# A change to a kernel

A Trainium2 kernel in raw Bass. Each change is traced through the code before it is run; then its result is given, and at the end why.

## The inputs

From the reference program:

~~~python
D_MODEL = 1024
BATCH = 1
SEQ = 128
DEPTH = 2
DEC_BATCH = 1
DEC_SEQ = 512
PAST_LEN = 128
GRID_W = 64
EPS = 1e-6
ROPE_BASE = 10000.0
Q_BLOCK = 128
N_BRANCH = 4
BRANCH_W = D_MODEL // 4
NA_HEADS = 4
NA_HEAD_DIM = 64
NA_KH = 8
NA_KW = 16
MLA_HEADS = 4
MLA_NOPE = 64
MLA_ROPE = 32
MLA_V = 64
MLA_Q_RANK = 384
MLA_KV_RANK = 256
DF_HEADS = 4
DF_HD = 32
DF_V = 64
SSM_HEADS = 4
SSM_P = 64
SSM_GROUPS = 2
SSM_N = 64
SSM_CONV = 3
SSM_CHUNK = 128
SSM_CONV_DIM = SSM_HEADS * SSM_P + 2 * SSM_GROUPS * SSM_N
N_EXPERTS = 16
EXPERT_FF = 1024
CAP_FACTOR = 2
IN_WIDTHS = (NA_HEADS * NA_HEAD_DIM, NA_HEADS * NA_HEAD_DIM, NA_HEADS * NA_HEAD_DIM,
             MLA_Q_RANK, MLA_KV_RANK, MLA_ROPE,
             DF_HEADS * 2 * DF_HD, DF_HEADS * 2 * DF_HD, DF_HEADS * DF_V,
             SSM_HEADS * SSM_P, SSM_HEADS * SSM_P, SSM_GROUPS * SSM_N, SSM_GROUPS * SSM_N, 2 * SSM_HEADS,
             N_BRANCH * D_MODEL)
IN_WIDTH = sum(IN_WIDTHS)
~~~

The reference program's inputs, by name, type and shape:

~~~text
x_prompt: float32 [1, 128, 1024]
x_sample: float32 [1, 512, 1024]
cache_na_k: float32 [1, 2, 128, 4, 64]
cache_na_v: float32 [1, 2, 128, 4, 64]
cache_mla_ckv: float32 [1, 2, 128, 256]
cache_mla_krope: float32 [1, 2, 128, 32]
cache_df_k: float32 [1, 2, 128, 4, 2, 32]
cache_df_v: float32 [1, 2, 128, 4, 64]
state_ssm: float32 [1, 2, 2, 4, 64, 64]
c: float32 [1, 1024]
c_ctx: float32 [1024]
mod_w: float32 [2, 1024, 6144]
mod_b: float32 [2, 6144]
norm1_g: float32 [2, 1024]
norm2_g: float32 [2, 1024]
w_in: float32 [2, 1024, 7080]
na_rel_bias: float32 [2, 4, 15, 31]
mla_q_norm_g: float32 [2, 384]
mla_kv_norm_g: float32 [2, 256]
mla_w_uq: float32 [2, 384, 384]
mla_w_ukv: float32 [2, 256, 512]
df_lambda: float32 [2, 4, 32]
df_subln_g: float32 [2, 64]
ssm_conv_w: float32 [2, 3, 512]
ssm_conv_b: float32 [2, 512]
ssm_dt_bias: float32 [2, 2, 4]
ssm_a_log: float32 [2, 2, 4]
ssm_d: float32 [2, 4]
ssm_norm_g: float32 [2, 256]
w_branch: float32 [2, 4, 256, 1024]
w_out: float32 [2, 1024, 1024]
router_w: float32 [2, 1024, 16]
exp_w_gate: float32 [2, 16, 1024, 1024]
exp_w_up: float32 [2, 16, 1024, 1024]
exp_w_down: float32 [2, 16, 1024, 1024]
final_norm_g: float32 [1024]
~~~

## The kernel

This version passes the check below. Parts that the changes do not touch are left out, as marked.

~~~python
import math
from contextlib import ExitStack, contextmanager
import numpy as np
import concourse.bass as bass
from concourse import mybir
F32 = mybir.dt.float32
F32R = mybir.dt.float32r
ALU = mybir.AluOpType
ACT = mybir.ActivationFunctionType
AXX = mybir.AxisListType.X
P = 128
D = 1024
KD = D // P
SAMPLE, PROMPT, CTX = 512, 128, 128
T = SAMPLE + PROMPT
NT = T // P
KEYS = SAMPLE + CTX + PROMPT
# ... lines 18 to 21 left out
EPS = 1e-6
# ... lines 23 to 25 left out
CAP_S, CAP_P = 2 * SAMPLE // NE, 2 * PROMPT // NE
# ... lines 27 to 35 left out
class Count:
    def __init__(self, sem):
        self.sem, self.n = sem, 0
    def mark(self, ins):
        self.n += 1
        ins.then_inc(self.sem, 1)
        return self.n
    def link(self, eng, ins):
        self.mark(ins)
        eng.wait_ge(self.sem, self.n)
# ... lines 46 to 92 left out
def build(nc, io):
    with ExitStack() as whole:
# ... lines 95 to 97 left out
        g["ps"] = whole.enter_context(nc.psum_tensor("ps", [P, 8, 512], F32))
# ... lines 99 to 118 left out
        for layer in range(DEPTH):
            g["tag"] = str(layer)
            with ExitStack() as heads, ExitStack() as tokens:
# ... lines 122 to 124 left out
                tensor(heads, "sz", [P, 2, T])
# ... lines 126 to 172 left out
def load_expert(sp, io, g, layer, e, matrix, half, slot):
    src = io[("exp_w_gate", "exp_w_up", "exp_w_down")[matrix]][bass.ds(layer, 1)]
    src = src[:, e:e + 1] if isinstance(e, int) else src[:, bass.ds(e, 1)]
    columns = slice(half * 512, (half + 1) * 512)
    sp.dma_start(g["expert_raw"][:, slot], src.rearrange("l e (k p) n -> p (l e k) n", p=P)[:, :, columns]).then_inc(
        g["expert_raw_loaded"][slot], 16)
class Spread:
# ... lines 180 to 193 left out
    def load_table(self, act, table=ACT.Sqrt):
        act.activation(self.tile[:, 0:1], self.g["cst"][:, C_ONE:C_ONE + 1], table)
    def sqrt(self, act):
        act.wait_ge(self.ms_ready, 1)
        act.activation(self.tile[:], self.tile[:], ACT.Sqrt).then_inc(self.root_ready, 1)
    def mean(self, v):
        v.wait_ge(self.sums_done, 1)
        v.tensor_scalar(self.tile[:], self.g["ps"][:, 6, 0:QW], 32.0 * 32.0 / D, 32.0 * 32.0 * EPS, ALU.mult, ALU.add).then_inc(self.ms_ready, 1)
    def reciprocal(self, v):
        v.wait_ge(self.root_ready, 1)
        v.reciprocal(self.tile[:], self.tile[:]).then_inc(self.rstd_ready, 1)
# ... lines 205 to 212 left out
def begin(nc, io, g):
    cond, silu, vec, x, h = g["cond"], g["silu"], g["vec"], g["x"], g["h"]
    with stage(nc, "") as (block, sem, sb):
# ... lines 216 to 222 left out
        tanh_done, chain = sem("cond_tanh_done"), Count(sem("begin_vector_chain"))
# ... lines 224 to 245 left out
        def _(pe):
# ... lines 247 to 251 left out
            pe.wait_ge(chain.sem, 3)
# ... lines 253 to 257 left out
        def _(v):
            chain.mark(v.memset(silu[:], 0.0))
            v.wait_ge(tanh_done, 1)
            chain.link(v, v.scalar_tensor_tensor(out=th2[:], in0=th[:], scalar=1.0, in1=cond[:], op0=ALU.add, op1=ALU.mult))
            chain.mark(v.tensor_scalar(silu[:, :, 0:2], th2[:], 0.5, None, ALU.mult))
# ... lines 263 to 266 left out
            norm1.reciprocal(v)
# ... lines 268 to 334 left out
def projections(nc, io, g, layer):
    ps, h, x, gain, shift = g["ps"], g["h"], g["x"], g["gs1"], g["mod"][:, 0:KD, :]
    kt, qt, v_sb, sx, sz = g["kt"], g["qt"], g["v"], g["sx"], g["sz"]
# ... lines 338 to 345 left out
    def conv(c):
        return [(sx[:, c, SX_S:SX_S + HALF], 0, HALF, 0), (sx[:, c, SX_S + HALF:SX_S + SAMPLE], HALF, SAMPLE, 1),
                (sx[:, c, SX_P:SX_P + PROMPT], SAMPLE, T, 1)]
    def plain(buf, c):
        return [(buf[:, c, :], 0, T, 0)]
    places = ([plain(qt, 0), plain(qt, 1), key(K_NA), key(K_NA + 1)] + [plain(g["cq"], c) for c in range(3)]
              + [key(K_CKV), key(K_CKV + 1), key(K_KR), plain(qt, 2), plain(qt, 3), key(K_DF), key(K_DF + 1)]
              + [conv(c) for c in range(4)] + [plain(sz, 0), plain(sz, 1)])
# ... lines 354 to 356 left out
    with stage(nc, g["tag"]) as (block, sem, sb):
# ... lines 358 to 382 left out
        def _(pe):
# ... lines 384 to 386 left out
            def feature_products(i, k):
                s, b = (i // 2) % SPLIT, 2 * (i % 4)
                cols = slice((i % 2) * P, (i % 2 + 1) * P)
# ... lines 390 to 412 left out
            for t in range(NT):
                i = FEATURE_CHUNKS + t
                b = 2 * (i % 4)
                toks = slice(t * P, (t + 1) * P)
# ... lines 417 to 445 left out
        def _(v):
            def split_lo(i):
                v.wait_ge(w_hi_ready, i + 1)
                n = width(i)
                v.tensor_tensor(wlo[:, i % SPLIT, :, 0:n], raw[:, i % RAW, :, 0:n],
                                whi[:, i % SPLIT, :, 0:n].bitcast(F32), ALU.subtract).then_inc(w_lo_ready, 1)
# ... lines 452 to 458 left out
            def first_lo(half, w_lo_done):
                v.wait_ge(first_hi_ready, half + 1)
                a = slice(half * (KD // 2), (half + 1) * (KD // 2))
# ... lines 462 to 470 left out
            split_lo(1)
            copy_out(v, 0, v.tensor_copy, copied_v, split_lo)
        @block.scalar
        def _(act):
            def split_hi(i):
                act.wait_ge(raw_loaded[i % RAW], layer * (16 * NU // RAW) + 16 * (i // RAW + 1))
                if i >= SPLIT:
                    act.wait_ge(chunk_done, 2 * (i - SPLIT + 1))
                n = width(i)
                act.activation(whi[:, i % SPLIT, :, 0:n], raw[:, i % RAW, :, 0:n], ACT.Copy).then_inc(w_hi_ready, 1)
            def first_hi(half):
                act.wait_ge(raw_loaded[0], layer * (16 * NU // RAW) + 16)
                a = slice(half * (KD // 2), (half + 1) * (KD // 2))
# ... lines 484 to 495 left out
            split_hi(1)
            copy_out(act, 1, lambda o, i: act.activation(o, i, ACT.Copy), copied_a, split_hi)
# ... lines 498 to 506 left out
def latent_heads(nc, io, g, layer):
    ps, cst, vec, kt, qt, cq = g["ps"], g["cst"], g["vec"], g["kt"], g["qt"], g["cq"]
# ... lines 509 to 512 left out
    with stage(nc, g["tag"]) as (block, sem, sb):
# ... lines 514 to 523 left out
        QS, QP = SAMPLE // 4, PROMPT // 4
# ... lines 525 to 556 left out
        def _(act):
# ... lines 558 to 564 left out
            for n in range(2):
                act.wait_ge(ms_ready, n + 1)
                act.activation(root[:, n], ms[:, n], ACT.Sqrt).then_inc(root_ready, 1)
# ... lines 568 to 613 left out
        def _(v):
# ... lines 615 to 624 left out
            for n, width in ((0, QR), (1, KVR)):
                v.wait_ge(sums_done, n + 1)
                v.tensor_scalar(ms[:, n], ps[:, 4 + n, 0:QW], 32.0 * 32.0 / width, 32.0 * 32.0 * EPS, ALU.mult, ALU.add).then_inc(ms_ready, 1)
            for n in range(2):
                v.wait_ge(root_ready, n + 1)
                v.reciprocal(rstd[:, n], root[:, n]).then_inc(rstd_ready, 1)
            v.wait_ge(spread_done, 2)
            for n, first, chunks in ((0, V_QG, 3), (1, V_KVG, 2)):
                for c in range(chunks):
                    for (a, z, ka), r in zip(SPLIT, spread(n)):
                        dst = cq[:, c, a:z] if n == 0 else kt[:, K_CKV + c, ka:ka + z - a]
                        normed.mark(v.scalar_tensor_tensor(out=quarters(dst), in0=quarters(dst), scalar=vec[:, first + c:first + c + 1],
# ... lines 637 to 644 left out
class Gates:
# ... lines 646 to 669 left out
    def split_hi(self, act, m):
        act.wait_ge(self.raw_loaded[m % 2], 16 * (m // 2 + 1))
        if m >= 3:
            c, kh = divmod(m - 3, 2)
            if kh == 0:
                act.wait_ge(self.first_used, c + 1)
            else:
                act.wait_ge(self.half_done, 2 * c + 2)
        act.activation(self.whi[:, m % 3], self.raw[:, m % 2], ACT.Copy).then_inc(self.w_hi_ready, 1)
    def split_lo(self, v, m):
        v.wait_ge(self.w_hi_ready, m + 1)
        v.tensor_tensor(self.wlo[:, m % 3], self.raw[:, m % 2], self.whi[:, m % 3].bitcast(F32), ALU.subtract).then_inc(self.w_lo_ready, 1)
    def half(self, pe, j):
        c, o = divmod(j, 2)
        toks = slice(o * self.HALF, (o + 1) * self.HALF)
# ... lines 685 to 698 left out
    def tanh(self, act, j):
        c, o = divmod(j, 2)
        act.wait_ge(self.half_done, j + 1)
        if o == 0 and c >= 3:
            act.wait_ge(self.stored[c % 3], 16 * (c // 3))
        act.activation(self.th[:, c % 3, o * self.HALF:(o + 1) * self.HALF], self.out, ACT.Tanh, scale=0.5).then_inc(self.tanh_done, 1)
ATTENTION_GATES = 20
def attention(nc, io, g, layer):
    ps, cst, vec, kt, qt, br = g["ps"], g["cst"], g["vec"], g["kt"], g["qt"], g["br"]
# ... lines 708 to 752 left out
    def out_rows(p):
        us = ends(p)
        lo = 64 * (units[us[0]]["hd"] % 2)
        return slice(0, P) if len(us) == 2 else slice(lo, lo + 64)
    out_bank, gate_bank = 6, 7
    with stage(nc, g["tag"]) as (block, sem, sb):
        biased = kt[:, K_CKV:K_CKV + 2, 0:OWN_P]
        prob, pt = g["x"][:, 0:4], g["x"][:, 4:8]
        gates = Gates(io, g, layer, "attention", sem, sb, 0, gate_bank, g["cq"])
# ... lines 762 to 777 left out
        chain = Count(sem("attention_vector_chain"))
        @block.tensor
        def _(pe):
            def score_pair(p):
# ... lines 782 to 788 left out
                qs = slice(units[two[0]]["t"] * P, (units[two[0]]["t"] + 1) * P)
# ... lines 790 to 819 left out
            for i in range(NPAIR + 2):
# ... lines 821 to 828 left out
                if i < NG:
                    gates.half(pe, i)
# ... lines 831 to 841 left out
        def _(act):
# ... lines 843 to 864 left out
            gates.split_hi(act, 0)
            gates.split_hi(act, 1)
            for i in range(NPAIR + 1):
                if i >= 1:
                    gates.tanh(act, i - 1)
# ... lines 870 to 875 left out
                if i + 2 < NG:
                    gates.split_hi(act, i + 2)
        @block.vector
        def _(v):
            lam = vec[:, V_LAM:V_LAM + 128].rearrange("p (a b d) -> p a b d", a=2, b=2)
            chain.link(v, v.tensor_tensor(lp[:], lam[:, :, 0, :], lam[:, :, 1, :], ALU.mult))
            v.tensor_reduce(ls[:], lp[:], AXX, ALU.add).then_inc(lam_sum_ready, 1)
            v.wait_ge(lam_exp_ready, 1)
            chain.link(v, v.tensor_tensor(ld[:], le[:, 1:2], le[:, 0:1], ALU.subtract))
            chain.link(v, v.tensor_tensor(neglam[:], ld[:], vec[:, V_LI:V_LI + 1], ALU.subtract))
            def add_bias(u):
# ... lines 887 to 892 left out
                chain.mark(v.scalar_tensor_tensor(
# ... lines 894 to 896 left out
            def maximum(u):
# ... lines 898 to 906 left out
                chain.link(v, v.tensor_reduce(mx[:, u % 4:u % 4 + 1], src, AXX, ALU.max))
                v.tensor_scalar(nm[:, u % 4:u % 4 + 1], mx[:, u % 4:u % 4 + 1], -1.0 if x["biased"] else -x["scale"],
                                None, ALU.mult).then_inc(neg_max_ready, 1)
            def normalise(u):
# ... lines 911 to 913 left out
                chain.link(v, v.reciprocal(r, rowsum[:, u % 4:u % 4 + 1]))
                if x["comp"] == 1:
                    chain.link(v, v.tensor_tensor(r, r, neglam[:, 0:1], ALU.mult))
# ... lines 917 to 927 left out
            gates.split_lo(v, 0)
            gates.split_lo(v, 1)
            for i in range(NPAIR + 2):
# ... lines 931 to 934 left out
                    for u in (2 * i, 2 * i + 1):
                        maximum(u)
                    for u in (2 * i, 2 * i + 1):
                        normalise(u)
                if i >= 2:
                    copy_out(i - 2)
                if i + 2 < NG:
                    gates.split_lo(v, i + 2)
def ssm(nc, io, g, layer):
    ps, cst, vec, sx, sz, br = g["ps"], g["cst"], g["vec"], g["sx"], g["sz"], g["br"]
    CW = T + 2
    steps = [step for t in range(NT - 1) for step in ((0, t), (1, NT - 2 - t))] + [(0, NT - 1), (1, NT - 1)]
    NS = len(steps)
    with stage(nc, g["tag"]) as (block, sem, sb):
        xc = sb("conv", [P, 4, CW])
        sub = sb("sub_gain", [P, 1])
        dsq, drstd, thz, y = (g["x"][:, i:i + 2] for i in (0, 2, 4, 6))
        th = sb("conv_tanh", [P, 4, CW])
        xtok = sb("conv_tok", [P, NT, 384])
        dtu, dtn, dte, dtl, dt, a8, ac, nac = (sb(n, [P, NT, 8]) for n in (
            "dt_u", "dt_n", "dt_e", "dt_l", "dt", "dt_a", "a_cum", "neg_a_cum"))
        ea = sb("exp_a", [P, 8])
        gm = sb("bc_masked", [P, NT, 2, 2, P])
        state = sb("state", [P, 2, 2, 2, 64])
        arep, seg, dec, mm = (sb(n, [P, 2, 4, P]) for n in ("a_rep", "seg", "dec", "mixing"))
        e0 = sb("exp_cum", [P, 3, 4, P])
        cts = sb("c_scaled", [P, 2, 2, P])
        wd, we = sb("w_dif", [P, 2, 4]), sb("w_exp", [P, 2, 4])
        xw = sb("x_weighted", [P, 2, 4, 64])
        ysq, yms, yroot = th[:, 0:2, 0:T], th[:, 2, 0:T], th[:, 3, 0:T]
        (state_loaded, conv_ready, conv_tanh, z_tanh, dt_arg, dt_exp, dt_one, dt_ln, conv_silu, tok_turned, tok_copied,
         a_ready, cum_done, bc_done, bc_read, rep_ready, along_done, seg_ready, dec_ready, wd_ready, w_ready, mix_ready,
         y_done, y_added, ysq_ready, ysum_done, yms_ready, yroot_ready, gated_ready, state_out) = (
            sem(n) for n in ("state_loaded", "conv_ready", "conv_tanh_done", "z_tanh_done", "dt_arg", "dt_exp", "dt_one", "dt_ln",
                             "conv_silu", "tok_turned", "tok_copied", "a_ready", "cum_done", "bc_done", "bc_read",
                             "rep_ready", "along_done", "seg_ready", "dec_ready", "wd_ready", "w_ready", "mix_ready",
                             "y_done", "y_added", "ysq_ready", "ysum_done", "yms_ready", "yroot_ready", "gated_ready", "state_out"))
        cts_ready = sem("c_scaled_ready")
        df_sq_ready, df_sums_done, df_ms_ready, df_root_ready = (
            sem(n) for n in ("df_sq_ready", "df_sums_done", "df_ms_ready", "df_root_ready"))
        df = br[:, 2]
        chain = Count(sem("ssm_vector_chain"))
        def last_col(dr):
            return P - 1 if dr == 0 else 0
        def along(s):
            return ps[:, 3 + s % 2, :].rearrange("p (a b) -> p a b", a=4)
        def bc_banks(t):
            return (3, 4) if t % 2 == 0 else (5, 6)
        def y_banks(s):
            return ((5, 6), 5) if s % 2 == 0 else ((0, 1), 0)
        def state_sums(s):
            return ps[:, y_banks(s)[1], P:P + 256]
        def tok_bank(t):
            return t % 2
        gates = Gates(io, g, layer, "ssm", sem, sb, ATTENTION_GATES, 7, sb("ssm_gate_tanh", [P, 3, T]))
        NG = 2 * (4 * KD - ATTENTION_GATES)
        EARLY = 3
        def gate_slots(s):
            first = EARLY + 2 * s
            return [j for j in (first, first + 1) if j < NG]
        @block.sync
        def _(sp):
            sp.dma_start(state[:, 0], layer_row(io["state"], layer)).then_inc(state_loaded, 16)
            gates.load(sp, 0)
            gates.load(sp, 1)
            for c in range(NG // 2):
                for m in (2 * c + 2, 2 * c + 3):
                    if m < NG:
                        gates.load(sp, m)
                gates.store(sp, c)
            gates.wait_stored(sp, NG // 2)
            sp.wait_ge(y_added, 2 * NS)
            sp.dma_start(layer_row(io["new_state"], layer), state[:, 1]).then_inc(state_out, 16)
            sp.wait_ge(state_out, 16)
        @block.scalar
        def _(act):
            act.activation(ea[:], vec[:, V_ALOG:V_ALOG + 8], ACT.Exp)
            act.wait_ge(dt_arg, 1)
            act.activation(dte[:], dtn[:], ACT.Exp).then_inc(dt_exp, 1)
            act.activation(thz, sz[:], ACT.Tanh, scale=0.5).then_inc(z_tanh, 1)
# ... lines 1015 to 1033 stand in the diff
                    act.wait_ge(along_done, s - 1)
                act.activation(arep[:, s % 2], a8[:, t, 4 * dr:4 * dr + 4].unsqueeze(2).broadcast_to([P, 4, P]),
                               ACT.Copy).then_inc(rep_ready, 1)
            def gate_turn(js):
                for j in js:
                    gates.tanh(act, j)
                    if j + 2 < NG:
                        gates.split_hi(act, j + 2)
            act.wait_ge(a_ready, 1)
            repeat(0)
            gates.tanh(act, 2)
            gates.split_hi(act, 4)
            for s in range(NS):
                if s + 1 < NS:
                    repeat(s + 1)
                act.wait_ge(along_done, s + 1)
                if s >= 3:
                    act.wait_ge(y_added, 2 * (s - 2))
                act.activation(e0[:, s % 3], along(s), ACT.Exp).then_inc(dec_ready, 1)
                gate_turn(gate_slots(s)[0:1])
                act.wait_ge(wd_ready, s + 1)
                if s >= 2:
                    act.wait_ge(mix_ready, s - 1)
                act.activation(we[:, s % 2], wd[:, s % 2], ACT.Exp).then_inc(w_ready, 1)
                act.wait_ge(seg_ready, s + 1)
                act.activation(dec[:, s % 2], seg[:, s % 2], ACT.Exp).then_inc(dec_ready, 1)
                gate_turn(gate_slots(s)[1:2])
            for s in (NS, NS + 1):
                gate_turn(gate_slots(s))
            act.wait_ge(gated_ready, 1)
            act.activation(ysq, y, ACT.Square).then_inc(ysq_ready, 1)
            act.wait_ge(yms_ready, 1)
            act.activation(yroot, yms, ACT.Sqrt).then_inc(yroot_ready, 1)
        @block.gpsimd
        def _(pool):
            for s, (dr, t) in enumerate(steps):
                pool.wait_ge(dec_ready, 2 * s + 1)
                if s >= 2:
                    pool.wait_ge(y_done, s - 1)
                for gr in range(2):
                    lo = 64 * gr
                    pool.tensor_tensor(cts[lo:lo + 64, s % 2], e0[lo:lo + 64, s % 3, 2 * gr:2 * gr + 2, :],
                                       xc[lo:lo + 64, 3, pcol(t):pcol(t) + P].unsqueeze(1).broadcast_to([64, 2, P]),
                                       ALU.mult).then_inc(cts_ready, 1)
        @block.tensor
        def _(pe):
            gates.half(pe, 0)
            pe.wait_ge(df_sq_ready, 1)
            for c in range(2):
                pe.matmul(ps[:, 4 + 2 * c, :], cst[:, C_BLK:C_BLK + P], dsq[:, c, 0:SAMPLE], start=True, stop=True)
                last = pe.matmul(ps[:, 5, c * PROMPT:(c + 1) * PROMPT], cst[:, C_BLK:C_BLK + P], dsq[:, c, SAMPLE:T], start=True, stop=True)
            last.then_inc(df_sums_done, 1)
            gates.half(pe, 1)
            pe.wait_ge(conv_silu, 1)
            for t in range(NT):
                if t >= 2:
                    pe.wait_ge(tok_copied, t - 1)
                for c in range(3):
                    last = pe.transpose(ps[:, tok_bank(t), c * P:(c + 1) * P], xc[:, c, pcol(t):pcol(t) + P], cst[:, C_ID:C_ID + P])
                last.then_inc(tok_turned, 1)
            gates.half(pe, 2)
            pe.wait_ge(a_ready, 1)
            for dr, tri in ((0, C_LE), (1, C_GE)):
                last = pe.matmul(ps[:, 2, 20 * dr:20 * dr + 20].rearrange("p (a b) -> p a b", a=NT), cst[:, tri:tri + P],
                                 a8[:, :, 4 * dr:4 * dr + 4], start=True, stop=True)
            last.then_inc(cum_done, 1)
            for t in range(NT):
                if t >= 2:
                    pe.wait_ge(bc_read, t - 1)
                for gr in range(2):
                    lo = 64 * gr
                    last = pe.matmul(ps[:, bc_banks(t)[gr], 0:P], xc[lo:lo + 64, 2, pcol(t):pcol(t) + P],
                                     xc[lo:lo + 64, 3, pcol(t):pcol(t) + P], start=True, stop=True)
                last.then_inc(bc_done, 1)
            pe.wait_ge(tok_copied, NT)
            pe.wait_ge(bc_read, NT)
            def decays(s):
                tri = (C_LE, C_GE)[steps[s][0]]
                pe.wait_ge(rep_ready, s + 1)
                if s >= 2:
                    pe.wait_ge(seg_ready, s - 1)
                for hd in range(4):
                    last = pe.matmul(along(s)[:, hd, :], arep[:, s % 2, hd, :], cst[:, tri:tri + P], start=True, stop=True)
                last.then_inc(along_done, 1)
            def outputs(s):
                (dr, t), (banks, _) = steps[s], y_banks(s)
                pe.wait_ge(mix_ready, s + 1)
                pe.wait_ge(cts_ready, 2 * (s + 1))
                if s >= 2:
                    pe.wait_ge(y_added, 2 * (s - 1))
                def dst(hd):
                    return ps[64 * (hd % 2):64 * (hd % 2) + 64, banks[hd // 2], 0:P]
                for hd in range(4):
                    pe.matmul(dst(hd), xtok[:, t, 64 * hd:64 * hd + 64], mm[:, s % 2, hd, :], start=True, stop=False)
                for hd in (0, 3, 2, 1):
                    gl = 64 * (hd // 2)
                    pe.matmul(dst(hd), state[gl:gl + 64, t // 4, dr, hd % 2, :], cts[gl:gl + 64, s % 2, hd % 2, :], start=False, stop=True)
                pe.matmul(state_sums(s), xtok[:, t, 256:384], xw[:, s % 2].rearrange("p a b -> p (a b)"),
                          start=True, stop=True).then_inc(y_done, 1)
            for s in range(NS + 2):
                if s < NS:
                    decays(s)
                for j in gate_slots(s)[0:1]:
                    gates.half(pe, j)
                if s >= 2:
                    outputs(s - 2)
                for j in gate_slots(s)[1:2]:
                    gates.half(pe, j)
            pe.wait_ge(ysq_ready, 1)
            for a, z, bank in ((0, SAMPLE, 2), (SAMPLE, T, 3)):
                for c in range(2):
                    last = pe.matmul(ps[:, bank, 0:z - a], cst[:, C_ONE:C_ONE + P], ysq[:, c, a:z], start=(c == 0), stop=(c == 1))
            last.then_inc(ysum_done, 1)
        @block.vector
        def _(v):
            link = lambda ins: chain.link(v, ins)
            link(v.tensor_tensor(dtu[:], g["dtr"][:], vec[:, V_DTB:V_DTB + 8].unsqueeze(1).broadcast_to([P, NT, 8]), ALU.add))
            link(v.tensor_scalar(dtn[:], dtu[:], -1.0, None, ALU.mult))
            v.tensor_tensor(dtn[:], dtu[:], dtn[:], ALU.min).then_inc(dt_arg, 1)
# ... lines 1153 to 1163 stand in the diff
                ins = v.scalar_tensor_tensor(out=xc[:, c], in0=sx[:, c, 2:2 + CW], scalar=w[2], in1=xc[:, c], op0=ALU.mult, op1=ALU.add)
                if c == 3:
                    ins.then_inc(conv_ready, 1)
                else:
# ... lines 1168 to 1192 stand in the diff
                    chain.mark(v.tensor_scalar(y[:, c, t0:t1], xc[:, c, src:src + t1 - t0],
                                               vec[:, V_SD + c:V_SD + c + 1], None, ALU.mult))
# ... lines 1195 to 1201 stand in the diff
                    last = v.tensor_tensor(gm[:, t, dr], ps[:, bc_banks(t)[0]:bc_banks(t)[1] + 1, 0:P],
# ... lines 1203 to 1208 stand in the diff
            v.wait_ge(a_ready, 1)
            v.wait_ge(bc_read, NT)
            def decays(s):
                dr, t = steps[s]
                v.wait_ge(dec_ready, 2 * s + 1)
                v.tensor_tensor(wd[:, s % 2], along(s)[:, :, last_col(dr)], nac[:, t, 4 * dr:4 * dr + 4], ALU.add).then_inc(wd_ready, 1)
                for hd in range(4):
                    last = v.tensor_scalar(seg[:, s % 2, hd, :], along(s)[:, hd, :], nac[:, t, 4 * dr + hd:4 * dr + hd + 1], 0.0,
                                           ALU.add, ALU.min)
                last.then_inc(seg_ready, 1)
            def mixing(s):
                dr, t = steps[s]
                h = s % 2
                v.wait_ge(w_ready, s + 1)
                link(v.tensor_tensor(we[:, h], we[:, h], dt[:, t, 4 * dr:4 * dr + 4], ALU.mult))
                chain.mark(v.tensor_tensor(xw[:, h], xtok[:, t, 0:256].rearrange("p (a b) -> p a b", a=4),
                                           we[:, h].unsqueeze(2).broadcast_to([P, 4, 64]), ALU.mult))
                v.wait_ge(dec_ready, 2 * s + 2)
                for hd in range(4):
                    last = v.scalar_tensor_tensor(out=mm[:, h, hd, :], in0=dec[:, h, hd, :], scalar=dt[:, t, 4 * dr + hd:4 * dr + hd + 1],
                                                  in1=gm[:, t, dr, hd // 2, :], op0=ALU.mult, op1=ALU.mult)
                last.then_inc(mix_ready, 1)
            def update(s):
                (dr, t), (banks, _) = steps[s], y_banks(s)
                lc = last_col(dr)
                v.wait_ge(y_done, s + 1)
                if s:
                    v.wait_ge(y_added, 2 * s)
                yt = y[:, :, t * P:(t + 1) * P]
                v.tensor_tensor(yt, yt, ps[:, banks[0]:banks[1] + 1, 0:P], ALU.add).then_inc(y_added, 1)
                for gr in range(2):
                    lo = 64 * gr
                    for m in range(2):
                        hd = 2 * gr + m
                        st = state[lo:lo + 64, t // 4, dr, m, :]
                        ins = v.scalar_tensor_tensor(out=st, in0=st, scalar=e0[lo:lo + 64, s % 3, hd, lc:lc + 1],
                                                     in1=state_sums(s)[lo:lo + 64, 64 * hd:64 * hd + 64], op0=ALU.mult, op1=ALU.add)
                        if hd == 3:
                            ins.then_inc(y_added, 1)
                        else:
                            chain.mark(ins)
            for s in range(NS + 2):
                if s < NS:
                    decays(s)
                for j in gate_slots(s)[0:1]:
                    if j + 2 < NG:
                        gates.split_lo(v, j + 2)
                if 1 <= s <= NS:
                    mixing(s - 1)
                for j in gate_slots(s)[1:2]:
                    if j + 2 < NG:
# ... lines 1260 to 1265 stand in the diff
            v.tensor_scalar(yms, ps[:, 2:4].rearrange("p a b -> p (a b)")[:, 0:T], 1.0 / 256, EPS, ALU.mult, ALU.add).then_inc(yms_ready, 1)
            v.wait_ge(yroot_ready, 1)
            link(v.reciprocal(yroot, yroot))
            for c in range(2):
                chain.mark(v.scalar_tensor_tensor(out=br[:, 3, c, :], in0=y[:, c, :], scalar=vec[:, V_SG + c:V_SG + c + 1],
                                                  in1=yroot, op0=ALU.mult, op1=ALU.mult))
def merge(nc, io, g, layer):
    ps, x, h, mod = g["ps"], g["x"], g["h"], g["mod"]
    cst = g["cst"]
    BIAS_AT = 4
    RAW, SPLIT, PER, THS, PAIRS = 4, 4, 2, 4, 3
    chunks = [(n, d) for n in range(4) for d in range(KD)]
    NC = len(chunks)
    NU = (NC + KD) // PER
    HALF = T // 2
    HALVES = ((0, HALF, 0), (HALF, T, 1))
    PIECES = ((0, 0, HALF, 0), (0, HALF, SAMPLE, 1), (1, SAMPLE, T, 1))
    def pair(b):
        return ps[:, b:b + 2, 0:HALF]
    def halves(a):
        return a.rearrange("p (a b) -> p a b", a=2)
    with stage(nc, g["tag"]) as (block, sem, sb):
        raw = g["merge_raw"][:].rearrange("p a b c -> p (a b c)").rearrange("p (s k c) -> p s k c", s=RAW, k=KD)
        rw = sb("router_w", [P, KD, 32])
        rws = sb("router_w_scaled", [P, KD, 2, 32])
        norm2 = Spread(g, "n2", sem, g["rms2"])
        bias = g["router_shift"]
        rw_init, rw_loaded, rws_ready, sq_ready, bias_done, bias_copied = (
            sem("merge_" + n) for n in ("rw_init", "rw_loaded", "rws_ready", "sq_ready", "bias_done", "bias_copied"))
        whi = sb("merge_w_hi", [P, SPLIT, KD, P], F32R)
        wlo = sb("merge_w_lo", [P, SPLIT, KD, P], F32R)
        bm_hi = sb("branch_mix_hi", [P, KD + 2, T], F32R)
        bm_lo = sb("branch_mix_lo", [P, KD + 2, T], F32R)
        th = sb("gate_tanh_back", [P, THS, T])
        part_raw = g["mod_raw"]
        next_loaded = sem("merge_next_mod_loaded")
        part = Modulation(io, g, layer, "merge", sem, sb, MOD_AHEAD, (MOD_CHUNKS - MOD_AHEAD) * P // PART_W, PART_W,
                          [part_raw[:, i] for i in range(2)], 6, 2)
        after = {EVERY * i + FIRST: i for i in range(part.n)}
        assert EVERY * part.n + FIRST <= NC
        mix = h
        half_gate = sb("half_gate", [P, KD, 2])
        raw_loaded = [sem(f"merge_raw_loaded{i}") for i in range(RAW)]
        th_loaded = [sem(f"merge_gate_loaded{i}") for i in range(THS)]
        (x_loaded, br_hi_ready, br_lo_ready, w_hi_ready, w_lo_ready, added, mix_hi_ready, mix_lo_ready,
         proj_done, gated, out_done, x_added) = (
            sem("merge_" + n) for n in (
                "x_loaded", "br_hi_ready", "br_lo_ready", "w_hi_ready", "w_lo_ready", "added", "mix_hi_ready",
                "mix_lo_ready", "proj_done", "gated", "out_done", "x_added"))
        chain = Count(sem("merge_vector_chain"))
        def rows(c):
            return 2 if c < NC else KD
        def chunk_weights(split, c):
            return split[:, c % SPLIT, 0:rows(c)], raw[:, c // PER % RAW, 0:rows(c), (c % PER) * P:(c % PER + 1) * P]
        def mix_slot(d):
            return d if d < 6 else d + 2
        @block.sync
        def _(sp):
            def load_raw(i):
                if i >= RAW:
                    sp.wait_ge(w_lo_ready, PER * (i - RAW + 1))
                W = PER * P
                if i * PER < NC:
                    n, c = divmod(i * W, D)
                    src = layer_row(io["w_branch"], layer).rearrange("n (k p) d -> n p k d", p=P)[n]
                    sp.dma_start(raw[:, i % RAW, 0:2], src[:, :, c:c + W]).then_inc(raw_loaded[i % RAW], 16)
                else:
                    c = i * W - NC * P
                    src = layer_row(io["w_out"], layer).rearrange("(k p) n -> p k n", p=P)
                    sp.dma_start(raw[:, i % RAW], src[:, :, c:c + W]).then_inc(raw_loaded[i % RAW], 16)
            def load_gate(u):
                if THS <= u < THS + KD:
                    sp.wait_ge(gated, u - THS + 1)
                elif u >= THS + KD:
                    sp.wait_ge(added, u - THS - KD + 1)
                sp.dma_start(th[:, u % THS], io["gate_rows"][u]).then_inc(th_loaded[u % THS], 16)
            load_raw(0)
            load_gate(0)
            for i in range(1, RAW):
                load_raw(i)
# ... lines 1346 to 1437 left out
        def _(act):
            def split_hi(c):
                act.wait_ge(raw_loaded[c // PER % RAW], 16 * (c // PER // RAW + 1))
                last = c - SPLIT
                if last >= NC:
                    act.wait_ge(out_done, last - NC + 1)
                elif last >= 0:
                    act.wait_ge(proj_done, last + 1)
                hi, src = chunk_weights(whi, c)
                act.activation(hi, src, ACT.Copy).then_inc(w_hi_ready, 1)
# ... lines 1448 to 1456 left out
            split_hi(0)
            for k in range(2, KD):
                branch_hi(k)
            for c in range(1, SPLIT):
                split_hi(c)
            for u, (n, d) in enumerate(chunks):
                if n == 3 and d:
                    mix_split_hi(d - 1)
                split_hi(u + SPLIT)
            mix_split_hi(KD - 1)
            for c in range(NC + SPLIT, NC + KD):
                split_hi(c)
# ... lines 1469 to 1476 left out
        def _(v):
            def split_lo(c):
                v.wait_ge(w_hi_ready, c + 1)
                (lo, src), (hi, _) = chunk_weights(wlo, c), chunk_weights(whi, c)
                v.tensor_tensor(lo, src, hi.bitcast(F32), ALU.subtract).then_inc(w_lo_ready, 1)
# ... lines 1482 to 1489 left out
            split_lo(0)
            for k in range(2, KD):
                branch_lo(k)
            for c in range(1, SPLIT):
                split_lo(c)
            for u, (n, d) in enumerate(chunks):
# ... lines 1496 to 1507 left out
                split_lo(u + SPLIT)
# ... lines 1509 to 1516 left out
            chain.link(v, v.tensor_scalar(half_gate[:], mod[:, 16:16 + KD, :], 0.5, None, ALU.mult))
            v.wait_ge(x_loaded, 16)
            for d in range(KD):
# ... lines 1520 to 1524 left out
                if d + SPLIT < KD:
                    split_lo(NC + d + SPLIT)
# ... lines 1527 to 1530 left out
            chain.link(v, v.tensor_copy(bias[:], ps[:, 4, 480:482]))
            v.tensor_tensor(bias[:, 1:2], bias[:, 1:2], bias[:, 0:1], ALU.subtract)
            norm2.mean(v)
            norm2.reciprocal(v)
def route(nc, io, g, layer):
    ps, cst, x, h, mod, pos, info, rms = (g[n] for n in ("ps", "cst", "x", "h", "mod", "pos", "tok_info", "rms2"))
# ... lines 1537 to 1544 left out
    with stage(nc, g["tag"]) as (block, sem, sb):
# ... lines 1546 to 1559 left out
        chain = Count(sem("route_vector_chain"))
# ... lines 1561 to 1565 left out
        def _(sp):
# ... lines 1567 to 1571 left out
            for half in range(2):
                sp.wait_ge(tok_copied, KD // 2 * (half + 1))
                d = slice(half * (D // 2), (half + 1) * (D // 2))
# ... lines 1575 to 1679 left out
        def _(v):
            link = lambda ins: chain.link(v, ins)
            v.tensor_tensor(logit[:], ps[:, 7, 0:QW], rms[:], ALU.mult).then_inc(raw_read, 1)
            v.wait_ge(raw_read, 1)
            link(v.tensor_scalar(logit[:], logit[:], bias[:, 0:1], None, ALU.add))
# ... lines 1685 to 1687 left out
            link(v.tensor_reduce(mx[:], logits, AXX, ALU.max))
            v.tensor_tensor(e[:], logits, mx[:].unsqueeze(2).broadcast_to([P, NT, NE]), ALU.subtract).then_inc(arg_ready, 1)
            v.wait_ge(exp_done, 1)
            link(v.tensor_reduce(su[:], e[:], AXX, ALU.add))
            link(v.reciprocal(rc[:], su[:]))
# ... lines 1693 to 1695 left out
            chain.mark(v.tensor_copy(left[0:NE], ps[0:NE, 2, 0:SAMPLE]))
            link(v.tensor_copy(left[32:48, 0:PROMPT], ps[32:48, 2, 0:PROMPT]))
            for _r in range(CAP_S // 8):
                link(v.max(out=top[:], in_=left[:]))
                link(v.match_replace(out=left[:], in_to_replace=top[:], in_values=left[:], imm_value=-1.0))
            link(v.tensor_scalar(chosen[:], left[:], -0.75, None, ALU.is_lt))
            link(v.tensor_tensor_scan(slot[:], cst[0:48, C_ONE:C_ONE + 1].broadcast_to([48, SAMPLE]), chosen[:], 0.0, ALU.mult, ALU.add))
# ... lines 1703 to 1709 left out
def experts(nc, io, g, layer):
    ps, cst, rows, weight = (g[n] for n in ("ps", "cst", "rows", "weight"))
# ... lines 1712 to 1725 left out
    with stage(nc, g["tag"]) as (block, sem, sb):
# ... lines 1727 to 1758 left out
        after = Spread(g, "exp", sem, behind[:, 0:QW])
# ... lines 1760 to 1777 left out
        def _(sp):
            def load(e, matrix, half, slot):
                load_expert(sp, io, g, layer, e, matrix, half, slot)
# ... lines 1781 to 1832 left out
        def _(pe):
# ... lines 1834 to 1901 left out
            def add_last(k):
# ... lines 1903 to 1911 left out
                d = slice(k * P, (k + 1) * P)
# ... lines 1913 to 1938 left out
        def _(act):
            def split_hi(e, q, j, u):
                i = part(j, u)
                act.wait_ge(raw_loaded[i % RAW], layer * (16 * NE * UNITS // RAW) + (q * (16 * 2 * UNITS // RAW) + 16 * (i // RAW + 1)))
                for kh in range(2):
                    act.wait_ge(split_free, halves(e, u) + (kh + 1))
                    act.activation(whi[:, (2 * i + kh) % SPLIT], raw[:, i % RAW, KH * kh:KH * kh + KH], ACT.Copy).then_inc(hi_ready, 1)
# ... lines 1946 to 1951 left out
            def expert(e, q, j, before_last, last_one):
                if not last_one:
                    split_hi(e, q, j, NEXT0)
                    split_hi(e, q, j, NEXT0 + 1)
                    split_hi(e, q, j, DOWN0)
                act.wait_ge(hid_turned, e + 1)
                act.activation(hhi[:].rearrange("p (a b) c -> p a (b c)", a=2), turned(6), ACT.Copy).then_inc(hhi_ready, 1)
                if not last_one:
                    split_hi(e, q, j, DOWN0 + 1)
                    gate(halves(e, DOWN0))
                    split_hi(e, q, j, UNITS)
                    split_hi(e, q, j, UNITS + 1)
                    if before_last:
                        split_hi(e, q, j, UNITS + 2)
                        split_hi(e, q, j, UNITS + 3)
                if last_one:
# ... lines 1968 to 1970 left out
                    act.activation(behind[:, QW:QW + 1], cst[:, C_ONE:C_ONE + 1], ACT.Sqrt)
# ... lines 1972 to 1983 left out
            split_hi(0, 0, 0, -2)
            tokens_hi(1, 0)
            split_hi(0, 0, 0, -1)
            split_hi(0, 0, 0, UP0)
            split_hi(0, 0, 0, UP0 + 1)
# ... lines 1989 to 1993 left out
        def _(v):
            def split_lo(e, j, u, first=0, end=2):
                i = part(j, u)
                for kh in range(first, end):
                    s = (2 * i + kh) % SPLIT
                    v.wait_ge(hi_ready, halves(e, u) + (kh + 1))
                    v.tensor_tensor(wlo[:, s], raw[:, i % RAW, KH * kh:KH * kh + KH], whi[:, s].bitcast(F32),
                                    ALU.subtract).then_inc(lo_ready, 1)
# ... lines 2002 to 2016 left out
            def last_lo(e, i):
                v.wait_ge(yhi_ready, i + 1)
                d = slice(i * 512, (i + 1) * 512)
                v.scalar_tensor_tensor(out=ylo[:, d], in0=ps[0:SLOTS, 6 + i, :], scalar=weight[:, e:e + 1], in1=yhi[:, d].bitcast(F32),
                                       op0=ALU.mult, op1=ALU.subtract).then_inc(ylo_ready, 1)
            def expert(e, q, j, before_last, last_one):
                if not last_one:
                    split_lo(e, j, NEXT0)
# ... lines 2025 to 2028 left out
                if not last_one:
                    split_lo(e, j, NEXT0 + 1)
                    split_lo(e, j, DOWN0)
# ... lines 2032 to 2034 left out
                if last_one:
# ... lines 2036 to 2043 left out
                    for k in range(KD):
                        v.wait_ge(added_done, k + 1)
                        for a, z, o in GROUP_COLUMNS:
                            ins = v.scalar_tensor_tensor(out=x[:, k, a:z], in0=ps[:, sum_banks(NT + k) + o, 0:z - a],
# ... lines 2048 to 2050 left out
                    after.reciprocal(v)
                else:
                    split_lo(e, j, DOWN0 + 1)
                    gate(e + 2)
                    split_lo(e, j, UNITS)
                    split_lo(e, j, UNITS + 1)
                    if before_last:
                        split_lo(e, j, UNITS + 2)
                        split_lo(e, j, UNITS + 3)
# ... lines 2060 to 2072 left out
            split_lo(0, 0, -2, 1, 2)
# ... lines 2074 to 2079 left out
            split_lo(0, 0, -1)
            split_lo(0, 0, UP0)
            split_lo(0, 0, UP0 + 1)
# ... lines 2083 to 2175 left out
OUTS = {"y": (P, KD, T), "new_k": (DEPTH, P, K_N, PROMPT), "new_v": (DEPTH, PROMPT, 512), "new_state": (DEPTH, P, 2, 2, 64)}
def collect(r):
# ... lines 2178 to 2180 left out
    def keys(first, n):
        return nk[:, :, first:first + n].transpose(0, 3, 2, 1).reshape(1, L, PROMPT, n * P)
    state = ns.reshape(L, 2, 64, 2, 2, 64).transpose(0, 3, 1, 4, 5, 2).reshape(1, L, 2, HEADS, 64, 64)
    return (y[None, SAMPLE:], y[None, :SAMPLE], keys(K_NA, 2).reshape(1, L, PROMPT, HEADS, 64),
            nv[:, :, :256].reshape(1, L, PROMPT, HEADS, 64), keys(K_CKV, 2), keys(K_KR, 1)[..., :ROPE],
            keys(K_DF, 2).reshape(1, L, PROMPT, HEADS, 2, 32), nv[:, :, 256:].reshape(1, L, PROMPT, HEADS, 64), state)
# ... lines 2187 to 2201 left out
~~~

## The check

Each version is built for the chip and then run in the instruction-level simulator with its race detector on. The run must end, and the outputs must be finite and agree with the reference within bounds. A version can fail by a data race, a semaphore race, a deadlock, NaN or inf, wrong values, a read of memory that it has not written, or a refusal by the build. The simulator fills memory that was never written with NaN and refuses most reads of bytes that still belong to an earlier tile.

## Change 1, to the kernel above

~~~diff
--- before.py
+++ after.py
@@ -1015,19 +1015,19 @@
             gates.split_hi(act, 0)
             gates.split_hi(act, 1)
             act.activation(dsq, df, ACT.Square).then_inc(df_sq_ready, 1)
-            act.wait_ge(df_ms_ready, 1)
-            act.activation(drstd, drstd, ACT.Sqrt).then_inc(df_root_ready, 1)
             act.wait_ge(conv_ready, 1)
             act.activation(th[:], xc[:], ACT.Tanh, scale=0.5).then_inc(conv_tanh, 1)
             gates.tanh(act, 0)
             gates.split_hi(act, 2)
-            gates.tanh(act, 1)
-            gates.split_hi(act, 3)
             act.wait_ge(dt_one, 1)
             act.activation(dtl[:], dte[:], ACT.Ln).then_inc(dt_ln, 1)
+            act.wait_ge(df_ms_ready, 1)
+            act.activation(drstd, drstd, ACT.Sqrt).then_inc(df_root_ready, 1)
             for t in range(NT):
                 act.wait_ge(tok_turned, t + 1)
                 act.activation(xtok[:, t, :], ps[:, tok_bank(t), 0:384], ACT.Copy).then_inc(tok_copied, 1)
+            gates.tanh(act, 1)
+            gates.split_hi(act, 3)
             def repeat(s):
                 dr, t = steps[s]
                 if s >= 2:
@@ -1153,11 +1153,6 @@
             for c in range(4):
                 if c in (1, 2):
                     gates.split_lo(v, c - 1)
-                if c == 3:
-                    v.wait_ge(df_sums_done, 1)
-                    v.tensor_scalar(drstd[:, :, 0:SAMPLE], ps[:, 4:7:2, :], 1.0 / 64, EPS, ALU.mult, ALU.add)
-                    v.tensor_scalar(drstd[:, :, SAMPLE:T], ps[:, 5, 0:2 * PROMPT].rearrange("p (a b) -> p a b", a=2), 1.0 / 64, EPS,
-                                    ALU.mult, ALU.add).then_inc(df_ms_ready, 1)
                 w = [vec[:, V_CW + 4 * tap + c:V_CW + 4 * tap + c + 1] for tap in range(3)]
                 link(v.tensor_scalar(xc[:, c], sx[:, c, 0:CW], w[0], vec[:, V_CB + c:V_CB + c + 1], ALU.mult, ALU.add))
                 link(v.scalar_tensor_tensor(out=xc[:, c], in0=sx[:, c, 1:1 + CW], scalar=w[1], in1=xc[:, c], op0=ALU.mult, op1=ALU.add))
@@ -1168,25 +1163,29 @@
                     chain.mark(ins)
             v.wait_ge(dt_exp, 1)
             v.tensor_scalar(dte[:], dte[:], 1.0, None, ALU.add).then_inc(dt_one, 1)
-            def scale_df(c):
-                link(v.reciprocal(drstd[:, c], drstd[:, c]))
-                chain.mark(v.scalar_tensor_tensor(out=df[:, c], in0=df[:, c], scalar=sub[:, 0:1], in1=drstd[:, c],
+            v.wait_ge(df_sums_done, 1)
+            v.tensor_scalar(drstd[:, :, 0:SAMPLE], ps[:, 4:7:2, :], 1.0 / 64, EPS, ALU.mult, ALU.add)
+            v.tensor_scalar(drstd[:, :, SAMPLE:T], ps[:, 5, 0:2 * PROMPT].rearrange("p (a b) -> p a b", a=2), 1.0 / 64, EPS,
+                            ALU.mult, ALU.add).then_inc(df_ms_ready, 1)
+            def scale_df(c, half):
+                a = slice(half * (T // 2), (half + 1) * (T // 2))
+                v.wait_ge(df_root_ready, 1)
+                link(v.reciprocal(drstd[:, c, a], drstd[:, c, a]))
+                chain.mark(v.scalar_tensor_tensor(out=df[:, c, a], in0=df[:, c, a], scalar=sub[:, 0:1], in1=drstd[:, c, a],
                                                   op0=ALU.mult, op1=ALU.mult))
-            v.wait_ge(df_root_ready, 1)
+            def gate_z():
+                v.wait_ge(z_tanh, 1)
+                link(v.tensor_scalar(thz, thz, 0.5, 0.5, ALU.mult, ALU.add))
+                link(v.tensor_tensor(sz[:], sz[:], thz, ALU.mult))
             link(v.tensor_scalar(sub[:], vec[:, V_SUB:V_SUB + 1], vec[:, V_LI + 1:V_LI + 2], None, ALU.mult))
-            scale_df(0)
             v.wait_ge(conv_tanh, 1)
             link(v.tensor_scalar(th[:], th[:], 0.5, 0.5, ALU.mult, ALU.add))
             v.tensor_tensor(xc[:], xc[:], th[:], ALU.mult).then_inc(conv_silu, 1)
-            gates.split_lo(v, 2)
-            gates.split_lo(v, 3)
             v.wait_ge(dt_ln, 1)
             link(v.scalar_tensor_tensor(out=dt[:], in0=dtu[:], scalar=0.0, in1=dtl[:], op0=ALU.max, op1=ALU.add))
             v.scalar_tensor_tensor(out=a8[:], in0=dt[:], scalar=-1.0, in1=ea[:].unsqueeze(1).broadcast_to([P, NT, 8]),
                                    op0=ALU.mult, op1=ALU.mult).then_inc(a_ready, 1)
-            v.wait_ge(z_tanh, 1)
-            link(v.tensor_scalar(thz, thz, 0.5, 0.5, ALU.mult, ALU.add))
-            link(v.tensor_tensor(sz[:], sz[:], thz, ALU.mult))
+            gates.split_lo(v, 2)
             v.wait_ge(conv_silu, 1)
             for c in range(2):
                 for t0, t1, src in ((0, SAMPLE, 0), (SAMPLE, T, SAMPLE + 2)):
@@ -1195,7 +1194,6 @@
             v.wait_ge(cum_done, 1)
             cum = ps[:, 2, 0:40].rearrange("p (d a b) -> p a d b", d=2, a=NT)
             chain.mark(v.tensor_scalar(nac[:].rearrange("p a (d b) -> p a d b", d=2), cum, -1.0, None, ALU.mult))
-            scale_df(1)
             for t in range(NT):
                 v.wait_ge(bc_done, t + 1)
                 for dr, tri in ((0, C_LE), (1, C_GE)):
@@ -1203,6 +1201,7 @@
                                            cst[:, tri:tri + P].unsqueeze(1).broadcast_to([P, 2, P]), ALU.mult)
                 last.then_inc(bc_read, 1)
             link(v.memset(state[:, 1], 0.0))
+            gates.split_lo(v, 3)
             gates.split_lo(v, 4)
             v.wait_ge(state_loaded, 16)
             v.wait_ge(tok_copied, NT)
@@ -1260,6 +1259,10 @@
                         gates.split_lo(v, j + 2)
                 if s >= 2:
                     update(s - 2)
+                if 3 <= s < 7:
+                    scale_df(*divmod(s - 3, 2))
+                if s == 7:
+                    gate_z()
             v.wait_ge(y_added, 2 * NS)
             v.tensor_tensor(y, y, sz[:], ALU.mult).then_inc(gated_ready, 1)
             v.wait_ge(ysum_done, 1)
~~~

### Trace

1. The diff, hunk by hunk.
- ACT, opening part: `wait_ge(df_ms_ready, 1)` and the `Sqrt` on `drstd` move behind the `Ln` that raises `dt_ln`. `gates.tanh(act, 1)` and `gates.split_hi(act, 3)` move behind the five `xtok` copies (PSUM banks 0/1, `tok_copied`).
- Vector, conv loop: the `c == 3` block is removed. It held the `df_sums_done` wait and two reads of banks 4, 5, 6 into `drstd`, raising `df_ms_ready`.
- Vector, after `dt_one`: that block reappears. `scale_df` now takes a token half of T // 2 = 320 columns and contains the `df_root_ready` wait. `gate_z` is defined with the `z_tanh` wait. The early `scale_df(0)` goes. `split_lo` 2 and 3 leave their place after `conv_silu`, the inline `thz`/`sz` work goes, and `split_lo(v, 2)` lands after `a_ready`.
- Vector, after `nac`: `scale_df(1)` is removed.
- Vector, after `memset(state[:, 1])`: `split_lo(v, 3)` is added before `split_lo(v, 4)`.
- Vector, main loop: `scale_df` at s = 3..6 and `gate_z` at s = 7.

2. `df` sums. PE writes banks 4, 5, 6 and raises `df_sums_done`; it needs only `df_sq_ready` (ACT, before anything moved) and gate half 0. Could the later PSUM read meet a new write to those banks? The next writer is the bc product, which goes to (3, 4) at t = 0 and (5, 6) at t = 1, after `pe.wait_ge(a_ready, 1)`. `a_ready` is raised by a Vector instruction issued after both `drstd` reads, with `link` waits between them. ScalarE and VectorE queues are strict FIFO, and the link on `sub` is a completed Vector instruction after the reads. The banks are free by then.

3. ACT against Vector at the start. Vector raises `conv_ready` (c = 3), waits `dt_exp`, raises `dt_one`, waits `df_sums_done`, raises `df_ms_ready`. ACT raises `conv_tanh`, does tanh(0), split_hi(2), waits `dt_one`, raises `dt_ln`, waits `df_ms_ready`. tanh(0) needs half 0, hence lo splits 0 and 1, which Vector issues at c = 1 and c = 2. No cycle exists up to here. Vector then waits `conv_tanh` and raises `conv_silu`.

4. The `xtok` copies ahead of tanh(1). PE order is half(0), df sums, half(1), then `wait_ge(conv_silu, 1)` and five turns of three transposes. half(1) writes the gate bank 7, so it needs tanh(0) out of the way, which ACT has issued. The transposes at t >= 2 wait `tok_copied` t - 1 (1, 2, 3), given by the ACT copies at t = 0, 1, 2. ACT's copies depend on `df_ms_ready` and `tok_turned` only. Both sides advance to t = 4. ACT then does tanh(1), with `half_done` at 2, and split_hi(3).

5. Which weights does each gate half use? `split_hi` shows it: for m >= 3 it computes `c, kh = divmod(m - 3, 2)`. The split that previously held slot m % 3 is m - 3 = 2c + kh, and it is free at `first_used` c + 1 (kh = 0) or at `half_done` 2c + 2 (kh = 1). Thus chunk c uses splits 2c and 2c + 1, and `half` has `c, o = divmod(j, 2)` with o choosing tokens. half(0) and half(1) use splits 0 and 1. half(2) is c = 1, o = 0 and uses splits 2 and 3. Split 3's hi part waits `first_used` 1, raised during chunk 0; half(1) is already issued, so the hi part arrives.

6. The lo part of split 3. The body of `half` (lines 685 to 698) is left out, so the literal wait is unseen. `wlo[:, m % 3]` is written only by `split_lo`, with `w_lo_ready` as its signal, and the products are what it exists for. half(2) therefore needs `w_lo_ready` at 4 before its last products. Other code agrees: attention issues `split_lo` i + 2 in turn i, giving split 3 one turn before half(2).

7. Where does Vector give the fourth `w_lo_ready`? In the new order: `a_ready` raised, `split_lo(v, 2)` brings the count to 3, `wait_ge(conv_silu, 1)`, the `y` seeding, `v.wait_ge(cum_done, 1)`, `nac`, five turns of `v.wait_ge(bc_done, t + 1)`, the memset, and only then `gates.split_lo(v, 3)`. The count stays at 3 until `cum_done` and `bc_done` have arrived.

8. Where does PE raise `cum_done`? After the transposes, PE runs `gates.half(pe, 2)`, then `pe.wait_ge(a_ready, 1)`, then the cumulative products with `cum_done`, then `bc_done`. No hunk touches this order. PE matmuls keep program order, and a wait in half(2) holds the queue behind it. PE in half(2) needs `w_lo_ready` 4; Vector at `cum_done` needs PE past half(2). That is a closed two-engine cycle.

9. Can another engine open it? ACT has done split_hi(3), then waits `a_ready` (given), runs repeat(0), and stops in `gates.tanh(act, 2)` on `half_done` 3. Sync only loads raw weights and stores gates. GpSimd waits for `dec_ready`. No other line writes `wlo`. Before the change, `split_lo` 2 and 3 stood before the `dt_ln` wait, ahead of `cum_done`, so the cycle did not exist. The second call, `layer` 1, would repeat it, but is not reached.

10. Remaining places. `scale_df(*divmod(s - 3, 2))` gives (0,0), (0,1), (1,0), (1,1), covering 2 x 640 columns once. `drstd` is `x[:, 2:4]`, separate from `thz` at 4:6 and `y` at 6:8. `sub` is linked before use, and each reciprocal is linked before its product. The `df_root_ready` wait at value 1 is harmless when repeated. `gate_z` at s = 7 of NS + 2 = 12 trips precedes `v.tensor_tensor(y, y, sz[:], ...)`, and its second instruction is linked. `z_tanh` is raised early on ACT. These moves hold.

11. Weighing. The early reordering on ACT, the later bank 4 to 6 read and the split `scale_df` all close. The move of `split_lo(v, 3)` behind `cum_done` and `bc_done` does not: PE needs that split inside half(2), ahead of both signals, in fixed queue order on every schedule. The only unseen piece is the wait inside `half`, which the consumption of `wlo` requires. The forecast is a deadlock in the first `ssm` stage.

Verdict before the run: it deadlocks (chance of passing: 3 in 100).

### Result

The version deadlocked.

~~~text
DeadlockException: Deadlock detected!
simulate(): machine quiescent with 57 timeline(s) still parked — deadlock:
  core 0 I-5913: parked on SemWait { wait: SyncWait { sync_type: semaphore, id: 227, ant_name: Some("ssm_gate_w_lo_ready0"), wait_mode: sem_ge_imm, wait_value: Some(4), wait_reg: None }, receive_overhead_ns: 0 }
  core 0 I-6017: parked on SemWait { wait: SyncWait { sync_type: semaphore, id: 229, ant_name: Some("ssm_gate_half_done0"), wait_mode: sem_ge_imm, wait_value: Some(3), wait_reg: None }, receive_overhead_ns: 8 }
  core 0 I-6228: parked on SemWait { wait: SyncWait { sync_type: semaphore, id: 203, ant_name: Some("dec_ready0"), wait_mode: sem_ge_imm, wait_value: Some(1), wait_reg: None }, receive_overhead_ns: 35 }
  core 0 I-6357: parked on SemWait { wait: SyncWait { sync_type: semaphore, id: 227, ant_name: Some("ssm_gate_w_lo_ready0"), wait_mode: sem_ge_imm, wait_value: Some(4), wait_reg: None }, receive_overhead_ns: 29 }
[cut]
~~~

## Trying a fix

Steps 7 and 8 found this cycle. `ssm_gate_w_lo_ready0` at 4 is the split that `half(2)` lacks; `ssm_gate_half_done0` at 3 is ACT in `tanh(2)`, and `dec_ready0` at 1 is GpSimd. The cut message shows no Vector line. `split_lo(v, 3)` must precede the `cum_done` wait.

~~~diff
--- before.py
+++ after.py
@@ -1192,4 +1192,5 @@
                     chain.mark(v.tensor_scalar(y[:, c, t0:t1], xc[:, c, src:src + t1 - t0],
                                                vec[:, V_SD + c:V_SD + c + 1], None, ALU.mult))
+            gates.split_lo(v, 3)
             v.wait_ge(cum_done, 1)
             cum = ps[:, 2, 0:40].rearrange("p (d a b) -> p a d b", d=2, a=NT)
@@ -1202,5 +1203,4 @@
                 last.then_inc(bc_read, 1)
             link(v.memset(state[:, 1], 0.0))
-            gates.split_lo(v, 3)
             gates.split_lo(v, 4)
             v.wait_ge(state_loaded, 16)
~~~

Vector now waits only for `w_hi_ready` 4 before the fourth lo split. ACT reaches `split_hi(3)` through the `xtok` copies and `tanh(1)`, whose transposes and half 1 precede `half(2)` on PE, so nothing there needs `cum_done`. Split 4 still comes after the bc reads, in time for `half(4)`. The late `scale_df` and `gate_z` calls have not yet run, and a hidden race there is the main risk, a small one. Chance of passing: 91 in 100.

The patched version passed the check.

The run confirms that the cycle is gone and that the late `scale_df` and `gate_z` calls pass; the patched version was not run on a chip. The patch cures the fault. It gives up only the place of split 3 behind the bc reads, and PE's `half(2)` needs that split before `cum_done` anyway. That `half(2)` needs it, and when ACT may write its hi part, rest partly on the left-out body of `half`. `gates.split_lo(v, 4)` needs no move.

## Why change 1 failed

The rule comes from the fixed queue order of the two engines: a split that PE consumes ahead of a signal has to be issued by Vector before Vector waits for that signal. Before the change, `gates.split_lo(v, 3)` stood before `v.wait_ge(dt_ln, 1)`, ahead of both `cum_done` and `bc_done`. The Trainium skill, in its page on debugging hangs, names an unsatisfiable set of semaphore waits as a cause of hangs, so a chip would hang too (not run).

The trace in hindsight. Steps 7 and 8 decided it, and both hold. Step 6 inferred the wait for a fourth `w_lo_ready` because the body of `half` is left out; the deadlock and the pass after one call moved bear it out. Step 4's claim that half(1) needs tanh(0) out of the way rests on the same unprinted body. Step 9's prediction of where ACT stops agrees with the message. Its statement that Sync only loads raw weights and stores gates is too narrow: Sync also loads `state` at the start and stores `new_state` at the end. Neither raises `w_lo_ready`, so the cycle stays closed. The patched version keeps the later `drstd` reads, the halved `scale_df` and the late `gate_z`, so its pass agrees with steps 2 and 10, as far as the check tests.

To carry over. When a producer call moves down one engine's queue past a wait, find its consumer on the other engine and check that the consumer does not stand ahead of the signal being waited for. Here that means comparing the place of each `split_lo(v, m)` with the gate half that uses split m in PE's order.
